# PSUM tenant naming for the layer norms in the fused two-block kernel, with extra Vector-engine waits after rope and index selection

A Trainium2 kernel in raw Bass, reviewed for correctness before it was run.

## The reference

~~~python
import jax, jax.numpy as jnp
from jax import lax
import numpy as np
import math
D_MODEL = 1024
BATCH = 1
SEQ = 256
DEPTH = 1
D_MIX = D_MODEL
D_A = D_MIX // 2
D_B = D_MIX - D_A
HEAD_CH = 64
N_HEADS_A = D_A // HEAD_CH
N_HEADS_B = D_B // HEAD_CH
CONV_A_WIDTH = 3
CONV_B_WIDTH = 31
D_IN = 3 * D_A + 2 * D_B
N_GROUPS = 4
EXPERTS_PER_GROUP = 8
N_EXPERTS = N_GROUPS * EXPERTS_PER_GROUP
TOP_K_IN_GROUP = 2
D_EXPERT = D_MODEL // 2
EPS = 1e-6
def rmsnorm(x, g):
    xf = x.astype(jnp.float32)
    r = lax.rsqrt(jnp.mean(xf * xf, axis=-1, keepdims=True) + EPS)
    return (xf * r).astype(x.dtype) * g
def layernorm(x, g, b):
    xf = x.astype(jnp.float32)
    mu = jnp.mean(xf, axis=-1, keepdims=True)
    var = jnp.mean(jnp.square(xf - mu), axis=-1, keepdims=True)
    return ((xf - mu) * lax.rsqrt(var + EPS)).astype(x.dtype) * g + b
def head_rmsnorm(y, n_heads, gain):
    bsz, s, c = y.shape
    yh = y.reshape(bsz, s, n_heads, c // n_heads).astype(jnp.float32)
    yh = yh * lax.rsqrt(jnp.mean(yh * yh, axis=-1, keepdims=True) + EPS)
    return yh.reshape(bsz, s, c).astype(y.dtype) * gain
def depthwise_conv_centred(u, w):
    k = w.shape[0]
    pad = (k - 1) // 2
    return lax.conv_general_dilated(
        u, w[:, None, :].astype(u.dtype), window_strides=(1,), padding=[(pad, pad)],
        dimension_numbers=("NWC", "WIO", "NWC"), feature_group_count=u.shape[-1])
def mixer_block(h, w_in, conv_a_w, conv_b_w, conv_b_bias, ln_b_g, ln_b_b, beta_a, beta_b, w_out):
    proj = jnp.einsum("bsd,dc->bsc", h, w_in)
    a_in, a_b, a_c, b_val, b_gate = jnp.split(
        proj, [D_A, 2 * D_A, 3 * D_A, 3 * D_A + D_B], axis=-1)
    y_a = a_b * depthwise_conv_centred(a_c * a_in, conv_a_w)
    u = b_val * jax.nn.sigmoid(b_gate)
    u = depthwise_conv_centred(u, conv_b_w) + conv_b_bias
    y_b = jax.nn.silu(layernorm(u, ln_b_g, ln_b_b))
    y = jnp.concatenate([head_rmsnorm(y_a, N_HEADS_A, beta_a),
                         head_rmsnorm(y_b, N_HEADS_B, beta_b)], axis=-1)
    return jnp.einsum("bsc,cd->bsd", y, w_out)
def hierarchical_moe(h, w_route_group, b_route_group, w_route_expert, b_route_expert, w1, w3, w2):
    bsz, s, d = h.shape
    t = h.reshape(bsz * s, d)
    p_group = jax.nn.softmax((t @ w_route_group + b_route_group).astype(jnp.float32), axis=-1)
    g_idx = jnp.argmax(p_group, axis=-1)
    p_sel = jnp.take_along_axis(p_group, g_idx[:, None], axis=1)[:, 0]
    le = (t @ w_route_expert + b_route_expert).astype(jnp.float32)
    le = le.reshape(-1, N_GROUPS, EXPERTS_PER_GROUP)
    le_sel = jnp.take_along_axis(le, g_idx[:, None, None], axis=1)[:, 0]
    p_exp = jax.nn.softmax(le_sel, axis=-1)
    top_v, top_i = lax.top_k(p_exp, TOP_K_IN_GROUP)
    top_w = top_v / jnp.sum(top_v, axis=-1, keepdims=True)
    eid = g_idx[:, None] * EXPERTS_PER_GROUP + top_i
    combine = p_sel[:, None] * jnp.einsum(
        "tk,tke->te", top_w, jax.nn.one_hot(eid, N_EXPERTS, dtype=jnp.float32))
    combine = combine.astype(t.dtype)
    out = jnp.zeros_like(t)
    for e in range(N_EXPERTS):
        act = jax.nn.silu(t @ w1[e]) * (t @ w3[e])
        out = out + combine[:, e:e + 1] * (act @ w2[e])
    return out.reshape(bsz, s, d)
def first_inputs(seed: int = 0) -> dict:
    key = jax.random.key(seed)
    ks = jax.random.split(key, 20)
    f32 = jnp.float32
    nrm = lambda k, shape, scale: jax.random.normal(k, shape, f32) * scale
    L = DEPTH
    return {
        "x": jax.random.normal(ks[0], (BATCH, SEQ, D_MODEL), f32),
        "norm_mix_g": 1.0 + nrm(ks[1], (L, D_MODEL), 0.02),
        "w_in": nrm(ks[2], (L, D_MODEL, D_IN), D_MODEL ** -0.5),
        "conv_a_w": nrm(ks[3], (L, CONV_A_WIDTH, D_A), CONV_A_WIDTH ** -0.5),
        "conv_b_w": nrm(ks[4], (L, CONV_B_WIDTH, D_B), CONV_B_WIDTH ** -0.5),
        "conv_b_bias": nrm(ks[5], (L, D_B), 0.02),
        "ln_b_g": 1.0 + nrm(ks[6], (L, D_B), 0.02),
        "ln_b_b": nrm(ks[7], (L, D_B), 0.02),
        "beta_a": 1.0 + nrm(ks[8], (L, D_A), 0.02),
        "beta_b": 1.0 + nrm(ks[9], (L, D_B), 0.02),
        "w_out": nrm(ks[10], (L, D_MIX, D_MODEL), D_MIX ** -0.5),
        "norm_ffn_g": 1.0 + nrm(ks[11], (L, D_MODEL), 0.02),
        "w_route_group": nrm(ks[12], (L, D_MODEL, N_GROUPS), D_MODEL ** -0.5),
        "b_route_group": nrm(ks[13], (L, N_GROUPS), 0.01),
        "w_route_expert": nrm(ks[14], (L, D_MODEL, N_EXPERTS), D_MODEL ** -0.5),
        "b_route_expert": nrm(ks[15], (L, N_EXPERTS), 0.01),
        "w1": nrm(ks[16], (L, N_EXPERTS, D_MODEL, D_EXPERT), D_MODEL ** -0.5),
        "w3": nrm(ks[17], (L, N_EXPERTS, D_MODEL, D_EXPERT), D_MODEL ** -0.5),
        "w2": nrm(ks[18], (L, N_EXPERTS, D_EXPERT, D_MODEL), D_EXPERT ** -0.5),
        "norm_final_g": 1.0 + nrm(ks[19], (D_MODEL,), 0.02),
    }
def first_block(x, norm_mix_g, w_in, conv_a_w, conv_b_w, conv_b_bias, ln_b_g, ln_b_b,
              beta_a, beta_b, w_out, norm_ffn_g, w_route_group, b_route_group,
              w_route_expert, b_route_expert, w1, w3, w2, norm_final_g):
    for l in range(DEPTH):
        h = rmsnorm(x, norm_mix_g[l])
        x = x + mixer_block(h, w_in[l], conv_a_w[l], conv_b_w[l], conv_b_bias[l],
                            ln_b_g[l], ln_b_b[l], beta_a[l], beta_b[l], w_out[l])
        h = rmsnorm(x, norm_ffn_g[l])
        x = x + hierarchical_moe(h, w_route_group[l], b_route_group[l], w_route_expert[l],
                                 b_route_expert[l], w1[l], w3[l], w2[l])
    return rmsnorm(x, norm_final_g)
DEPTH_2 = 2
CHUNK = 64
HEAD_DIM = 64
H_A = 8
LEFT_CHUNKS = 8
REL_MAX = 256
H_B = 4
H_C = 8
H_IDX = 4
D_IDX = 64
TOPK_MAX = 256
H_X = 4
MEM_LEN = 256
D_FF = -(-8 * D_MODEL // (3 * 256)) * 256
QB = 128
ROPE_THETA = 10000.0
W_A = H_A * HEAD_DIM
W_B = H_B * 2 * HEAD_DIM
W_C = H_C * HEAD_DIM
IN_SPLITS = (W_A, W_A, W_A, W_B, W_B, W_B, W_C, W_C, W_C, H_IDX * D_IDX, D_IDX, H_IDX, 3 * D_MODEL)
N_IN = 3 * W_A + 3 * W_B + 3 * W_C + H_IDX * D_IDX + D_IDX + H_IDX + 3 * D_MODEL
REL_TABLE = CHUNK + REL_MAX
def rmsnorm_2(x, g):
    x32 = x.astype(jnp.float32)
    y = x32 * lax.rsqrt(jnp.mean(x32 * x32, axis=-1, keepdims=True) + EPS)
    return y.astype(x.dtype) * g
def rope_tables(seq):
    pos = jnp.arange(seq, dtype=jnp.float32)
    inv = ROPE_THETA ** (-jnp.arange(0, HEAD_DIM, 2, dtype=jnp.float32) / HEAD_DIM)
    ang = pos[:, None] * inv[None, :]
    return jnp.cos(ang), jnp.sin(ang)
def apply_rope(x, cos, sin):
    extra = x.ndim - 3
    shp = (cos.shape[0],) + (1,) * extra + (cos.shape[1],)
    c = cos.reshape(shp).astype(x.dtype)
    s = sin.reshape(shp).astype(x.dtype)
    x1, x2 = jnp.split(x, 2, axis=-1)
    return jnp.concatenate([x1 * c - x2 * s, x2 * c + x1 * s], axis=-1)
def masked_softmax(scores, mask):
    return jax.nn.softmax(jnp.where(mask, scores.astype(jnp.float32), -jnp.inf), axis=-1)
def chunk_band_attention(q, k, v, rel_bias):
    b, s, h, d = q.shape
    nc = s // CHUNK
    band = LEFT_CHUNKS + 1
    pad = ((0, 0), (LEFT_CHUNKS * CHUNK, 0), (0, 0), (0, 0))
    kp = jnp.pad(k, pad)
    vp = jnp.pad(v, pad)
    i = jnp.arange(CHUNK)[:, None]
    j = jnp.arange(band * CHUNK)[None, :]
    rel = jnp.clip(LEFT_CHUNKS * CHUNK + i - j, -(CHUNK - 1), REL_MAX) + (CHUNK - 1)
    bias = rel_bias[:, rel].astype(jnp.float32)
    key_off = jnp.arange(band * CHUNK) // CHUNK - LEFT_CHUNKS
    scale = d ** -0.5
    def one_chunk(n):
        start = n * CHUNK
        qn = lax.dynamic_slice_in_dim(q, start, CHUNK, axis=1)
        kn = lax.dynamic_slice_in_dim(kp, start, band * CHUNK, axis=1)
        vn = lax.dynamic_slice_in_dim(vp, start, band * CHUNK, axis=1)
        sc = jnp.einsum('bqhd,bkhd->bhqk', qn, kn).astype(jnp.float32) * scale + bias[None]
        valid = (n + key_off >= 0)[None, None, None, :]
        p = masked_softmax(sc, valid).astype(v.dtype)
        return jnp.einsum('bhqk,bkhd->bqhd', p, vn)
    o = lax.map(one_chunk, jnp.arange(nc))
    return o.transpose(1, 0, 2, 3, 4).reshape(b, s, h * d)
def diff_attention(q, k, v, lam, lambda_init, subln):
    b, s, h, _, d = q.shape
    key_chunk = jnp.arange(s) // CHUNK
    scale = d ** -0.5
    def one_block(n):
        qn = lax.dynamic_slice_in_dim(q, n * QB, QB, axis=1)
        sc = jnp.einsum('bqhcd,bkhcd->bhcqk', qn, k).astype(jnp.float32) * scale
        q_chunk = (n * QB + jnp.arange(QB)) // CHUNK
        valid = key_chunk[None, :] <= q_chunk[:, None]
        p = masked_softmax(sc, valid)
        a = p[:, :, 0] - lam * p[:, :, 1]
        return jnp.einsum('bhqk,bkhe->bqhe', a.astype(v.dtype), v)
    o = lax.map(one_block, jnp.arange(s // QB))
    o = o.transpose(1, 0, 2, 3, 4).reshape(b, s, h, 2 * d)
    o = rmsnorm_2(o, subln) * (1.0 - lambda_init)
    return o.reshape(b, s, h * 2 * d)
def dsa_attention(q, k, v, q_idx, k_idx, w_idx, topk):
    b, s, h, d = q.shape
    key_pos = jnp.arange(s)
    gather = jax.vmap(lambda t, idx: t[idx])
    scale = d ** -0.5
    def one_chunk(n):
        start = n * CHUNK
        qn = lax.dynamic_slice_in_dim(q, start, CHUNK, axis=1)
        qi = lax.dynamic_slice_in_dim(q_idx, start, CHUNK, axis=1)
        wi = lax.dynamic_slice_in_dim(w_idx, start, CHUNK, axis=1).astype(jnp.float32)
        logits = jnp.einsum('bqhd,bsd->bqhs', qi, k_idx).astype(jnp.float32) * D_IDX ** -0.5
        score = jnp.einsum('bqhs,bqh->bqs', jax.nn.relu(logits), wi)
        admissible = key_pos < start + CHUNK
        score = jnp.where(admissible[None, None, :], score, -jnp.inf)
        vals, idx = lax.top_k(score, topk)
        valid = jnp.isfinite(vals)
        kg = gather(k, idx)
        vg = gather(v, idx)
        sc = jnp.einsum('bqhd,bqkhd->bhqk', qn, kg).astype(jnp.float32) * scale
        p = masked_softmax(sc, valid[:, None]).astype(v.dtype)
        return jnp.einsum('bhqk,bqkhd->bqhd', p, vg)
    o = lax.map(one_chunk, jnp.arange(s // CHUNK))
    return o.transpose(1, 0, 2, 3, 4).reshape(b, s, h * d)
def memory_cross_attention(hn, mem_n, w_q, w_kv, w_o):
    b, s, _ = hn.shape
    m = mem_n.shape[1]
    q = (hn @ w_q).reshape(b, s, H_X, HEAD_DIM)
    kv = (mem_n @ w_kv).reshape(b, m, 2, H_X, HEAD_DIM)
    sc = jnp.einsum('bqhd,bmhd->bhqm', q, kv[:, :, 0]).astype(jnp.float32) * HEAD_DIM ** -0.5
    p = jax.nn.softmax(sc, axis=-1).astype(hn.dtype)
    o = jnp.einsum('bhqm,bmhd->bqhd', p, kv[:, :, 1]).reshape(b, s, H_X * HEAD_DIM)
    return o @ w_o
def swiglu(hn, w_gu, w_down):
    g, u = jnp.split(hn @ w_gu, 2, axis=-1)
    return (jax.nn.silu(g) * u) @ w_down
def second_inputs(seed: int = 0) -> dict:
    key = jax.random.key(seed)
    ks = jax.random.split(key, 20)
    def normal(k, shape, scale):
        return jax.random.normal(k, shape, jnp.float32) * scale
    def gain(k, shape):
        return 1.0 + normal(k, shape, 0.05)
    return {
        'x': normal(ks[0], (BATCH, SEQ, D_MODEL), 1.0),
        'mem': normal(ks[1], (BATCH, MEM_LEN, D_MODEL), 1.0),
        'norm_mix': gain(ks[2], (DEPTH_2, D_MODEL)),
        'w_in': normal(ks[3], (DEPTH_2, D_MODEL, N_IN), D_MODEL ** -0.5),
        'rel_bias_a': normal(ks[4], (DEPTH_2, H_A, REL_TABLE), 0.5),
        'lambda_vecs': normal(ks[5], (DEPTH_2, 4, HEAD_DIM), 0.1),
        'subln_b': gain(ks[6], (DEPTH_2, 2 * HEAD_DIM)),
        'w_up_a': normal(ks[7], (DEPTH_2, W_A, D_MODEL), W_A ** -0.5),
        'w_up_b': normal(ks[8], (DEPTH_2, W_B, D_MODEL), W_B ** -0.5),
        'w_up_c': normal(ks[9], (DEPTH_2, W_C, D_MODEL), W_C ** -0.5),
        'w_out': normal(ks[10], (DEPTH_2, D_MODEL, D_MODEL), D_MODEL ** -0.5),
        'norm_cross': gain(ks[11], (DEPTH_2, D_MODEL)),
        'w_q_x': normal(ks[12], (DEPTH_2, D_MODEL, H_X * HEAD_DIM), D_MODEL ** -0.5),
        'w_kv_x': normal(ks[13], (DEPTH_2, D_MODEL, 2 * H_X * HEAD_DIM), D_MODEL ** -0.5),
        'w_o_x': normal(ks[14], (DEPTH_2, H_X * HEAD_DIM, D_MODEL), (H_X * HEAD_DIM) ** -0.5),
        'norm_ffn': gain(ks[15], (DEPTH_2, D_MODEL)),
        'w_gu': normal(ks[16], (DEPTH_2, D_MODEL, 2 * D_FF), D_MODEL ** -0.5),
        'w_down': normal(ks[17], (DEPTH_2, D_FF, D_MODEL), D_FF ** -0.5),
        'mem_norm': gain(ks[18], (D_MODEL,)),
        'final_norm': gain(ks[19], (D_MODEL,)),
    }
def second_block(x, mem, norm_mix, w_in, rel_bias_a, lambda_vecs, subln_b, w_up_a, w_up_b, w_up_c,
              w_out, norm_cross, w_q_x, w_kv_x, w_o_x, norm_ffn, w_gu, w_down, mem_norm, final_norm):
    b, s, _ = x.shape
    topk = min(TOPK_MAX, s // 4)
    cos, sin = rope_tables(s)
    offsets = [int(o) for o in np.cumsum(IN_SPLITS)[:-1]]
    mem_n = rmsnorm_2(mem, mem_norm)
    shp_a = (b, s, H_A, HEAD_DIM)
    shp_b = (b, s, H_B, 2, HEAD_DIM)
    shp_c = (b, s, H_C, HEAD_DIM)
    for l in range(DEPTH_2):
        xn = rmsnorm_2(x, norm_mix[l])
        (qa, ka, va, qb, kb, vb, qc, kc, vc, qi, ki, wi, gates) = jnp.split(xn @ w_in[l], offsets, axis=-1)
        o_a = chunk_band_attention(qa.reshape(shp_a), ka.reshape(shp_a), va.reshape(shp_a), rel_bias_a[l])
        lam_init = 0.8 - 0.6 * math.exp(-0.3 * l)
        lv = lambda_vecs[l].astype(jnp.float32)
        lam = jnp.exp(jnp.sum(lv[0] * lv[1])) - jnp.exp(jnp.sum(lv[2] * lv[3])) + lam_init
        o_b = diff_attention(apply_rope(qb.reshape(shp_b), cos, sin), apply_rope(kb.reshape(shp_b), cos, sin),
                             vb.reshape(b, s, H_B, 2 * HEAD_DIM), lam, lam_init, subln_b[l])
        o_c = dsa_attention(apply_rope(qc.reshape(shp_c), cos, sin), apply_rope(kc.reshape(shp_c), cos, sin),
                            vc.reshape(shp_c),
                            apply_rope(qi.reshape(b, s, H_IDX, D_IDX), cos, sin),
                            apply_rope(ki[:, :, None, :], cos, sin)[:, :, 0],
                            wi * H_IDX ** -0.5, topk)
        g = jax.nn.sigmoid(gates).reshape(b, s, 3, D_MODEL)
        y = (g[:, :, 0] * (o_a @ w_up_a[l]) + g[:, :, 1] * (o_b @ w_up_b[l])
             + g[:, :, 2] * (o_c @ w_up_c[l]))
        x = x + y @ w_out[l]
        x = x + memory_cross_attention(rmsnorm_2(x, norm_cross[l]), mem_n, w_q_x[l], w_kv_x[l], w_o_x[l])
        x = x + swiglu(rmsnorm_2(x, norm_ffn[l]), w_gu[l], w_down[l])
    return rmsnorm_2(x, final_norm)
def setup_inputs(seed=0):
    out = dict(first_inputs(seed))
    for name, value in second_inputs(seed + 1).items():
        if name != "x":
            out[name + "_2"] = value
    return out
def reference(
    x, norm_mix_g, w_in, conv_a_w, conv_b_w, conv_b_bias, ln_b_g, ln_b_b, beta_a, beta_b, w_out,
    norm_ffn_g, w_route_group, b_route_group, w_route_expert, b_route_expert, w1, w3, w2,
    norm_final_g, mem_2, norm_mix_2, w_in_2, rel_bias_a_2, lambda_vecs_2, subln_b_2, w_up_a_2,
    w_up_b_2, w_up_c_2, w_out_2, norm_cross_2, w_q_x_2, w_kv_x_2, w_o_x_2, norm_ffn_2, w_gu_2,
    w_down_2, mem_norm_2, final_norm_2,
):
    x = first_block(
        x, norm_mix_g, w_in, conv_a_w, conv_b_w, conv_b_bias, ln_b_g, ln_b_b, beta_a, beta_b,
        w_out, norm_ffn_g, w_route_group, b_route_group, w_route_expert, b_route_expert, w1, w3,
        w2, norm_final_g,
    )
    return second_block(
        x, mem_2, norm_mix_2, w_in_2, rel_bias_a_2, lambda_vecs_2, subln_b_2, w_up_a_2,
        w_up_b_2, w_up_c_2, w_out_2, norm_cross_2, w_q_x_2, w_kv_x_2, w_o_x_2, norm_ffn_2,
        w_gu_2, w_down_2, mem_norm_2, final_norm_2,
    )
_drawn_inputs = setup_inputs
def setup_inputs(seed=0):
    import zlib
    import numpy as np
    out = dict(_drawn_inputs(seed))
    spreads = {}
    factors = {'b_route_group': 8.0, 'b_route_expert': 3.048, 'norm_cross_2': 6.014, 'mem_norm_2': 4.153}
    for name, (base, spread) in spreads.items():
        noise = np.random.default_rng([zlib.crc32(name.encode()), seed]).standard_normal(out[name].shape)
        drawn = base * np.exp(spread * noise) if base else spread * noise
        out[name] = __import__('jax').numpy.asarray(drawn.astype(out[name].dtype))
    for name, factor in factors.items():
        out[name] = (out[name] * factor).astype(out[name].dtype)
    return out
~~~

## The kernel before

This version deadlocked:

~~~text
DeadlockException: Deadlock detected!
simulate(): machine quiescent with 59 timeline(s) still parked — deadlock:
  core 0 I-3061: parked on SemWait { wait: SyncWait { sync_type: semaphore, id: 123, ant_name: Some("sums_done"), wait_mode: sem_ge_imm, wait_value: Some(2), wait_reg: None }, receive_overhead_ns: 8 }
  core 0 I-3063: parked on DeviceAcquire { device: Engine { engine: Activation, component: WAIT_STAGE }, role: OTHER, parts: DeviceParts { mask: 65535, mode: 0 } }
  core 0 I-3065: parked on DeviceAcquire { device: Engine { engine: Activation, component: WAIT_STAGE }, role: OTHER, parts: DeviceParts { mask: 65535, mode: 0 } }
  core 0 I-3067: parked on DeviceAcquire { device: Engine { engine: Activation, component: WAIT_STAGE }, role: OTHER, parts: DeviceParts { mask: 65535, mode: 0 } }
  core 0 I-3069: parked on DeviceAcquire { device: Engine { engine: Activation, component: WAIT_STAGE }, role: OTHER, parts: DeviceParts { mask: 65535, mode: 0 } }
  core 0 I-3071: parked on DeviceAcquire { device: Engine { engine: Activation, component: WAIT_STAGE }, role: OTHER, parts: DeviceParts { mask: 65535, mode: 0 } }
  core 0 I-3073: parked on DeviceAcquire { device: Engine { engine: Activation, component: WAIT_STAGE }, role: OTHER, parts: DeviceParts { mask: 65535, mode: 0 } }
  core 0 I-3075: parked on DeviceAcquire { device: Engine { engine: Activation, component: WAIT_STAGE }, role: OTHER, parts: DeviceParts { mask: 65535, mode: 0 } }
[cut]
~~~

Parts that the change does not touch are left out, as marked.

~~~python
from contextlib import ExitStack
import numpy as np
import concourse.bass as bass
from concourse import mybir
F32 = mybir.dt.float32
I32 = mybir.dt.int32
ALU = mybir.AluOpType
ACT = mybir.ActivationFunctionType
AX = mybir.AxisListType
P = 128
SEQ = 256
D = 1024
KD = D // P
TT = SEQ // P
HALF = 512
D_A = 512
CH = 64
TAPS_A, TAPS_B = 3, 31
PAD_A, PAD_B = 1, 15
EPS = 1e-6
N_GROUPS, PER_GROUP = 4, 8
N_EXPERTS = N_GROUPS * PER_GROUP
PAIRS = N_EXPERTS // 2
D_EXPERT = 512
SLOTS = 64
MAX_PASSES = SEQ // SLOTS
LAYERS = 2
CHUNK = 64
REL = 320
REL_ROW = CHUNK + REL
TOPK = min(256, SEQ // 4)
D_FF = 2816
KF = D_FF // P
SCALE = float(CH) ** -0.5
NEG = -1.0e30
LAYER_LINKS = 124
TAKEN = -3.0e38
RING = 6
PIECE = 4096
DUOS = 4
DUO = 1024
CONST = {}
_at = 0
for _name, _width in (("ident", P), ("mean_model", P), ("mean_mixb", P), ("mean_head", P), ("mean_sub", P),
                      ("rotate", P), ("before", P), ("ones", P), ("cos", SEQ), ("sin", SEQ), ("mask", SEQ),
                      ("iota", SLOTS), ("first", PER_GROUP)):
    CONST[_name] = (_at, _at + _width)
    _at += _width
N_CONST = _at
# ... lines 50 to 65 left out
MIX_PIECES = [("w_in", c) for c in (3, 4, 0, 2, 1)] + [("w_out", 0), ("w_out", 1)]
Q_A, K_A, V_A, Q_B, K_B, V_B, Q_C, K_C, V_C = (("in", 512 * i, 512) for i in range(9))
IDX = ("in", 4608, 324)
GATES = [("in", 4932 + 512 * i, 512) for i in range(6)]
DOWN = [(0, 3), (3, 6), (6, 9), (9, 12), (12, 15), (15, 18), (18, 22)]
LAYER_PIECES = ([Q_A, K_A, V_A, Q_B, K_B, V_B, IDX] + GATES[:4] + [Q_C, K_C, V_C] + GATES[4:]
                + [("up", b) for b in range(3)] + [("out", 0), ("out", 1), ("q_x",), ("kv_x",), ("o_x",)]
                + [("gu", i) for i in range(KF // 2)] + [("down", i) for i in range(len(DOWN))])
N_MIX, N_LAYER = len(MIX_PIECES), len(LAYER_PIECES)
assert N_LAYER % RING == 0
EARLY = (["mem0", "mem1", "x0", "x1", "n_mem", "n_mix"] + [f"win{i}" for i in range(5)]
         + ["ln_mean", "ln_var", "heads0", "heads1", "wout0", "wout1", "n_ffn", "tok0", "tok1", "logits", "rank"])
LATE = ["n_final"]
LAST = ["n_last", "out0", "out1"]
UNITS = ([("A", c, t) for c in range(4) for t in range(TT)] + [("B", c, t) for c in range(4) for t in range(TT)]
         + [("C", c, t) for c in range(4) for t in range(TT)] + [("X", c, t) for c in range(2) for t in range(TT)])
N_UNITS = len(UNITS)
ROPES = ["qb", "kb", "idx", "qc", "kc"]
def attention(first, last, extra):
    steps = []
    for s in range(first, last + 2):
        if s < last:
            steps.append(("scores", s))
        if first <= s - 1 < last:
            steps.append(("turn", s - 1))
        if first <= s - 2 < last:
            steps.append(("apply", s - 2))
        steps += extra.get(s, [])
    return steps
WORK = ([("norm", "mix"), ("lam",), ("proj", 0, "qa"), ("proj", 1, "ka"), ("proj_v", 2, "va"),
         ("proj", 3, "qb"), ("proj", 4, "kb"), ("rope", 0, "qb"), ("proj_v", 5, "vb"), ("rope", 1, "kb"),
         ("index_proj", 6)]
        + [("rope", 2, "idx")]
        + attention(0, 8, {1: [("gates", 7, 0)], 3: [("gates", 8, 1)], 5: [("gates", 9, 2)], 7: [("gates", 10, 3)]})
        + [("index", 0), ("index", 1), ("proj", 11, "qc"), ("proj", 12, "kc"), ("rope", 3, "qc"),
           ("proj_v", 13, "vc"), ("rope", 4, "kc")]
        + attention(8, 24, {12: [("gates", 14, 4)], 18: [("gates", 15, 5)]})
        + [("subln",)] + [("up", 16 + b, b) for b in range(3)]
        + [("out", 19, 0), ("out", 20, 1), ("norm", "cross"), ("cross_q", 21), ("cross_kv", 22)]
        + attention(24, 28, {}) + [("cross_o", 23), ("norm", "ffn")]
        + [("gate_up", 24 + i, i) for i in range(KF // 2)] + [("down",)])
def tenants(work):
    names = []
    for w in work:
        kind = w[0]
        if kind == "norm":
            names.append(f"n_{w[1]}")
        elif kind in ("proj", "proj_v"):
            names.append(f"p_{w[2]}")
        elif kind == "rope":
            names.append(f"r_{w[2]}")
        elif kind == "index_proj":
            names.append("p_idx")
        elif kind == "index":
            names.append(f"i_{w[1]}")
        elif kind == "gates":
            names.append(f"g_{w[2]}")
        elif kind == "scores":
            names.append(f"u_{w[1]}")
        elif kind == "subln":
            names.append("subln")
        elif kind == "up":
            names += [f"up_{w[2]}_0", f"up_{w[2]}_1"]
        elif kind == "out":
            names.append(f"out_{w[2]}")
        elif kind == "cross_q":
            names.append("xq")
        elif kind == "cross_kv":
            names.append("xkv")
        elif kind == "cross_o":
            names += ["xo_0", "xo_1"]
        elif kind == "gate_up":
            names.append(f"gu_{w[2]}")
        elif kind == "down":
            names += ["dn_0", "dn_1"]
    return names
class Duos:
    def __init__(self):
        self.before = [0] * DUOS
        self.at = {}
        self.per_layer = [0] * DUOS
        self.turn = 0
    def add(self, names, repeat=1):
        start = list(self.before)
        for name in names:
            d = self.turn % DUOS
            self.turn += 1
            self.at[name] = (d, self.before[d])
            self.before[d] += 1
        if repeat > 1:
            self.per_layer = [b - a for a, b in zip(start, self.before)]
            self.before = [b + (repeat - 1) * n for b, n in zip(self.before, self.per_layer)]
def build(nc, x, mem, cst, vec1, vec2, relpad, w_in, w_out, w1, w3, w2, w_in_2, w_up_a, w_up_b, w_up_c,
          w_out_2, w_q_x, w_kv_x, w_o_x, w_gu, w_down, out):
    duos = Duos()
    duos.add(EARLY)
    duos.add(LATE)
    duos.add(tenants(WORK), LAYERS)
    duos.add(LAST)
    with ExitStack() as ctx:
        def sb(name, shape, dt=F32):
            return ctx.enter_context(nc.sbuf_tensor(name, shape, dt))
        def sem(name):
            return ctx.enter_context(nc.semaphore(name))
        psum = ctx.enter_context(nc.psum_tensor("psum", [P, DUOS, DUO], F32))
        ring = sb("ring", [P, RING, PIECE])
        xT = sb("xT", [P, KD, SEQ])
        hT = sb("hT", [P, KD, SEQ])
        sq = sb("sq", [P, KD, SEQ])
        consts = sb("consts", [P, N_CONST])
        memT = sb("memT", [P, KD, SEQ])
# ... lines 177 to 199 left out
        def g1(name):
            a, b = VEC1[name]
            return v1[:, a:b]
        def g2(name):
            a, b = VEC2[name]
            return v2[:, a:b]
        ident = c("ident")
        def view(t, at, *dims):
            n = int(np.prod(dims))
            ap = t[:, at:at + n]
            if len(dims) == 2:
                return ap.rearrange("p (a b) -> p a b", a=dims[0])
# ... lines 212 to 246 left out
        def small(*dims):
            n = int(np.prod(dims))
            at = used[0]
            used[0] += n
            assert used[0] <= 1024
            return view(route, at, *dims) if len(dims) > 1 else route[:, at:at + n]
        G, E = N_GROUPS, PER_GROUP
        logit = small(TT, G + N_EXPERTS)
# ... lines 255 to 335 left out
        def _(sp):
# ... lines 337 to 348 left out
            def load_pair(q, n):
                for at, done, src, k in ((0, w1_done, w1_v, KD), (2, w3_done, w3_v, KD), (4, w2_done, w2_v, 4)):
                    sp.wait_ge(done, n + 1)
                    for e in range(2):
                        sp.dma_start(view(ring[:, at + e, :], 0, k, PIECE // k),
                                     src[bass.ds(q * 2 + e, 1)].rearrange("a p k n -> (a p) k n")
                                     ).then_inc(moe_full[at + e], 16)
            done_piece(sp, N_MIX - 1)
            with sp.Fori(0, PAIRS) as q:
# ... lines 358 to 409 left out
        def _(pe):
            mm = pe.matmul
            def transpose_tokens(names, src):
                for half, name in enumerate(names):
# ... lines 414 to 419 left out
                    last.then_inc(turned, 1)
            def sums(name, mean, source, chunks, l=0):
                enter(pe, name, l)
                for k in range(chunks):
# ... lines 424 to 445 left out
            for i in range(5):
                project(i, f"win{i}", hT)
            pe.wait_ge(conv_ready, 1)
            sums("ln_mean", c("mean_mixb"), cb, 4)
            pe.wait_ge(sq_ready, 3)
            sums("ln_var", c("mean_mixb"), sq, 4)
            pe.wait_ge(sq_ready, 4)
            for half in range(2):
                name = f"heads{half}"
                enter(pe, name)
                for k in range(4):
                    last = mm(view(duo(name), 0, 4, SEQ)[:, k, :], c("mean_head"), sq[:, half * 4 + k, :],
                              start=True, stop=True)
                last.then_inc(sums_done, 1)
# ... lines 460 to 462 left out
            pe.wait_ge(sq_ready, 5)
            sums("n_ffn", c("mean_model"), sq, KD)
            pe.wait_ge(h_ready, 3)
            enter(pe, "tok0")
            enter(pe, "tok1")
            for half in range(2):
                to = duo(f"tok{half}")
                for k in range(KD):
                    last = pe.transpose(to[:, k * P:(k + 1) * P], hT[:, k, half * P:(half + 1) * P], ident)
                last.then_inc(turned, 1)
            enter(pe, "logits")
            wr = view(g1("route_w"), 0, KD, N_GROUPS + N_EXPERTS)
            for t in range(TT):
                for k in range(KD):
                    last = mm(view(duo("logits"), 0, TT, N_GROUPS + N_EXPERTS)[:, t, :], hT[:, k, t * P:(t + 1) * P],
                              wr[:, k, :], start=(k == 0), stop=(k == KD - 1))
            last.then_inc(logits_done, 1)
# ... lines 480 to 492 left out
            with pe.Fori(0, n_pass) as p:
                with pe.Fori(0, PAIRS) as q:
# ... lines 495 to 505 left out
                    pe.wait_ge(xs_ready, n * 2 + 2)
                    for at, bank, done in ((0, 0, w1_done), (2, 1, w3_done)):
                        for e in range(2):
                            pe.wait_ge(moe_full[at + e], n * 16 + 16)
                        for k in range(KD):
                            for e in range(2):
                                rows = slice(e * SLOTS, (e + 1) * SLOTS)
                                last = mm(psum[rows, 1, bank * 512:bank * 512 + 512], xs[:, k, rows],
                                          view(ring[:, at + e, :], 0, KD, D_EXPERT)[:, k, :],
                                          start=(k == 0), stop=(k == KD - 1), skip_group_check=True)
                        last.then_inc(done, 1)
# ... lines 517 to 528 left out
                                          view(ring[:, 4 + e, :], 0, 4, D)[:, f, half * 512:half * 512 + 512],
                                          start=(f == 0), stop=(f == 3), skip_group_check=True)
                    last.then_inc(w2_done, 1)
                    pe.wait_ge(ysb_ready, n + 1)
                    for half, d in enumerate((0, 3)):
                        for k in range(4):
                            kk = half * 4 + k
                            last = mm(view(psum[:, d, :], 0, 4, SEQ)[:, k, :], ysb[:, kk * P:(kk + 1) * P], selwT,
                                      start=True, stop=True)
                        last.then_inc(scat_done, 1)
            pe.wait_ge(scat_added, n_pass * (2 * PAIRS) + 2)
            pe.wait_ge(sq_ready, 6)
            sums("n_final", c("mean_model"), sq, KD)
            with pe.Fori(0, LAYERS) as l:
                NORMS, SUMS_AT = 3, 4
                norm_no = 0
                for w in WORK:
                    kind = w[0]
                    if kind == "norm":
                        at = {"mix": 0, "cross": 2, "ffn": 3}[w[1]]
                        pe.wait_ge(sq_ready, l * 4 + 6 + at + 1)
                        sums(f"n_{w[1]}", c("mean_model"), sq, KD, l)
                        pe.wait_ge(h_ready, l * 3 + 4 + norm_no + 1)
                        norm_no += 1
                    elif kind == "proj":
                        project(N_MIX + w[1], f"p_{w[2]}", hT, l)
                    elif kind == "proj_v":
                        i, name = N_MIX + w[1], f"p_{w[2]}"
                        arrived(pe, i, l)
                        enter(pe, name, l)
                        wv = view(slot_of(i), 0, KD, HALF)
                        for t in range(TT):
                            for k in range(KD):
                                last = mm(duo(name)[:, t * 512:(t + 1) * 512], hT[:, k, t * P:(t + 1) * P], wv[:, k, :],
                                          start=(k == 0), stop=(k == KD - 1))
                        last.then_inc(piece_done, 1)
                    elif kind == "index_proj":
                        i = N_MIX + w[1]
                        arrived(pe, i, l)
                        enter(pe, "p_idx", l)
                        wx = view(slot_of(i), 0, KD, 324)
                        to = duo("p_idx")
                        for o in range(2):
                            for k in range(KD):
                                mm(to[:, o * SEQ:(o + 1) * SEQ], wx[:, k, o * P:(o + 1) * P], hT[:, k, :],
                                   start=(k == 0), stop=(k == KD - 1))
                        for half in range(2):
                            for k in range(KD):
                                mm(to[half * 64:half * 64 + 64, 512:512 + SEQ], wx[:, k, 256:320], hT[:, k, :],
                                   start=(k == 0), stop=(k == KD - 1))
                        for t in range(TT):
                            for k in range(KD):
                                last = mm(to[:, 768 + 4 * t:772 + 4 * t], hT[:, k, t * P:(t + 1) * P], wx[:, k, 320:324],
                                          start=(k == 0), stop=(k == KD - 1))
                        last.then_inc(piece_done, 1)
# ... lines 584 to 591 left out
                    elif kind == "index":
                        t = w[1]
                        nk = P * (t + 1)
                        name = f"i_{t}"
                        pe.wait_ge(rope_ready, l * 5 + 3)
                        enter(pe, name, l)
                        for h in range(4):
# ... lines 599 to 603 left out
                    elif kind == "gates":
                        project(N_MIX + w[1], f"g_{w[2]}", hT, l)
                    elif kind == "scores":
                        u = w[1]
# ... lines 608 to 610 left out
                        elif u == 8:
                            pe.wait_ge(rope_ready, l * 5 + 2)
                        elif u == 16:
                            pe.wait_ge(rope_ready, l * 5 + 5)
                        elif u == 24:
                            freed(pe, "xkv", l)
# ... lines 617 to 622 left out
                    elif kind == "turn":
                        u = w[1]
                        ukind, cc, qt, nk, _, _ = unit_aps(u)
                        pe.wait_ge(probs_ready, l * N_UNITS + u + 1)
                        at = 0
                        for r in range(1 if ukind == "B" else 2):
                            for kt in range(nk // P):
                                last = pe.transpose(duo(f"u_{u}")[:, at * P:(at + 1) * P],
                                                    probs[:, u % 3, r, kt * P:(kt + 1) * P], ident)
                                at += 1
                        last.then_inc(probsT_done, 1)
                    elif kind == "apply":
# ... lines 635 to 643 left out
                        else:
                            v = vx if ukind == "X" else vals[:, 0]
                            for r in range(2):
                                for kt in range(nt):
                                    at = r * nt + kt
                                    last = mm(to[64 * r:64 * r + 64, 512:512 + P],
                                              v[:, kt, (2 * cc + r) * CH:(2 * cc + r + 1) * CH],
                                              probsT[:, u % 2, at * P:(at + 1) * P],
                                              start=(kt == 0), stop=(kt == nt - 1))
                        last.then_inc(attn_done, 1)
# ... lines 654 to 731 left out
            pe.wait_ge(sq_ready, 6 + 4 * LAYERS + 1)
            sums("n_last", c("mean_model"), sq, KD)
            pe.wait_ge(h_ready, 4 + 3 * LAYERS + 1)
            for t in range(TT):
                enter(pe, f"out{t}")
                for k in range(KD):
                    last = pe.transpose(duo(f"out{t}")[:, k * P:(k + 1) * P], hT[:, k, t * P:(t + 1) * P], ident)
                last.then_inc(turned, 1)
        @block.scalar
        def _(act_e):
# ... lines 742 to 751 left out
            for half in range(2):
                act_e.wait_ge(turned, half + 1)
                copy(hT[:, half * 4:half * 4 + 4, :], view(duo(f"mem{half}"), 0, 4, SEQ)).then_inc(free_of(f"mem{half}"), 1)
            freed(act_e, "mem0")
            freed(act_e, "mem1")
            f(sq[:], hT[:], ACT.Square).then_inc(sq_ready, 1)
            for half in range(2):
                act_e.wait_ge(turned, half + 3)
                copy(xT[:, half * 4:half * 4 + 4, :], view(duo(f"x{half}"), 0, 4, SEQ)).then_inc(free_of(f"x{half}"), 1)
            act_e.wait_ge(pad_ready, 3)
            root("n_mem", 1).then_inc(std_ready, 1)
            freed(act_e, "x0")
            freed(act_e, "x1")
            f(sq[:], xT[:], ACT.Square).then_inc(sq_ready, 1)
            act_e.wait_ge(h_ready, 1)
            root("n_mix", 2).then_inc(std_ready, 1)
# ... lines 768 to 775 left out
            act_e.wait_ge(centred, 1)
            f(sq[:, 0:4], cb, ACT.Square).then_inc(sq_ready, 1)
            root("ln_var", 4).then_inc(std_ready, 1)
            act_e.wait_ge(yb_raw, 1)
# ... lines 780 to 783 left out
            act_e.wait_ge(conv_a_ready, 1)
            f(sq[:], yT, ACT.Square).then_inc(sq_ready, 1)
            for half in range(2):
                act_e.wait_ge(sums_done, 5 + half)
# ... lines 788 to 790 left out
            freed(act_e, "wout1")
            f(sq[:], xT[:], ACT.Square).then_inc(sq_ready, 1)
            root("n_ffn", 7).then_inc(std_ready, 1)
            for t in range(TT):
# ... lines 795 to 801 left out
            n_pass = act_e.value_load(passes[0:1, 0:1], min_val=1, max_val=MAX_PASSES)
            with act_e.Fori(0, n_pass) as p:
                with act_e.Fori(0, PAIRS) as q:
                    n = p * PAIRS + q
                    act_e.wait_ge(gathered, n + 1)
                    copy(xs, view(psum[:, 0, :], 0, KD, P)).then_inc(xs_ready, 1)
                    copy(selwT, psum[:, 3, 0:SEQ]).then_inc(xs_ready, 1)
                    act_e.wait_ge(w1_done, n + 2)
                    f(silu1, psum[:, 1, 0:512], ACT.Silu).then_inc(silu1_ready, 1)
                    act_e.wait_ge(hidT_done, n + 1)
                    copy(hidT, view(psum[:, 3, 512:1024], 0, 4, P)).then_inc(hidT_ready, 1)
                    act_e.wait_ge(w2_done, n + 2)
                    copy(ysb, psum[:, 2, :]).then_inc(ysb_ready, 1)
            act_e.wait_ge(scat_added, n_pass * (2 * PAIRS) + 2)
            f(sq[:], xT[:], ACT.Square).then_inc(sq_ready, 1)
            root("n_final", 8).then_inc(std_ready, 1)
            with act_e.Fori(0, LAYERS) as l:
                norm_no = 0
                for w in WORK:
                    kind = w[0]
                    if kind == "norm":
                        name = f"n_{w[1]}"
                        if w[1] == "mix":
                            act_e.wait_ge(x_ready, l + 1)
                        elif w[1] == "cross":
                            freed(act_e, "out_0", l)
                            freed(act_e, "out_1", l)
                        else:
                            freed(act_e, "xo_0", l)
                            freed(act_e, "xo_1", l)
                        f(sq[:], xT[:], ACT.Square).then_inc(sq_ready, 1)
                        act_e.wait_ge(h_ready, l * 3 + 4 + norm_no)
                        norm_no += 1
                        root(name, 8 + {"mix": 0, "cross": 2, "ffn": 3}[w[1]] + 1, l, 4).then_inc(std_ready, 1)
                    elif kind == "lam":
                        act_e.wait_ge(lam_dot, l + 1)
                        f(lam[:, 0:2], lam[:, 0:2], ACT.Exp).then_inc(lam_exp, 1)
                    elif kind == "proj":
                        done_piece(act_e, N_MIX + w[1], l)
                        name = w[2]
                        copy(heads[name], view(duo(f"p_{name}"), 0, 4, SEQ)).then_inc(free_of(f"p_{name}"), 1)
                    elif kind == "proj_v":
                        done_piece(act_e, N_MIX + w[1], l)
# ... lines 845 to 874 left out
                    elif kind == "index":
# ... lines 876 to 878 left out
                        if t:
                            act_e.wait_ge(selneg_ready, l * 2 + t)
                        f(relu[:, :, 0:nk], view(duo(f"i_{t}"), 0, 4, SEQ)[:, :, 0:nk], ACT.Relu, scale=SCALE
                          ).then_inc(relu_ready, 1)
                    elif kind == "subln":
                        freed(act_e, "u_15", l)
                        act_e.wait_ge(rope_ready, l * 5 + 5)
                        f(sq[:, 0:4], outs[:, 1], ACT.Square).then_inc(sq_ready, 1)
                        act_e.wait_ge(sums_done, l * 4 + 8 + 2)
                        f(sq[:, 4:8], view(duo("subln"), 0, 4, SEQ), ACT.Sqrt, bias=eps[:]).then_inc(std_ready, 1)
                    elif kind == "cross_q":
                        done_piece(act_e, N_MIX + w[1], l)
# ... lines 891 to 901 left out
            act_e.wait_ge(x_ready, LAYERS + 1)
            f(sq[:], xT[:], ACT.Square).then_inc(sq_ready, 1)
            root("n_last", 8 + 4 * LAYERS + 1).then_inc(std_ready, 1)
            for t in range(TT):
# ... lines 906 to 908 left out
        def _(v):
            chain = Chain(v, dve_chain)
            link = chain.link
            def wide(ap, shape):
                return ap.broadcast_to(shape)
            def norm(name, std_no, src, gain, dst, l=0, per=0):
                v.wait_ge(std_ready, l * per + std_no)
                link(v.reciprocal(rstd[:], std[:]))
# ... lines 917 to 980 left out
            for half in range(2):
                done_piece(v, 5 + half)
                part = xT[:, half * 4:half * 4 + 4, :]
                v.tensor_tensor(part, part, view(duo(f"wout{half}"), 0, 4, SEQ), ALU.add).then_inc(free_of(f"wout{half}"), 1)
            norm("n_ffn", 6, xT, g1("norm_ffn"), hT)
            v.wait_ge(logits_done, 1)
            nl = G + N_EXPERTS
# ... lines 988 to 1049 left out
            with v.Fori(0, n_pass) as p:
                with v.Fori(0, PAIRS) as q:
# ... lines 1052 to 1055 left out
                    v.wait_ge(silu1_ready, n + 1)
                    v.wait_ge(w3_done, n + 2)
                    v.tensor_tensor(hid, silu1, psum[:, 1, 512:1024], ALU.mult).then_inc(hid_ready, 1)
                    for half, d in enumerate((0, 3)):
                        v.wait_ge(scat_done, n * 2 + half + 1)
                        part = xT[:, half * 4:half * 4 + 4, :]
                        v.tensor_tensor(part, part, view(psum[:, d, :], 0, 4, SEQ), ALU.add).then_inc(scat_added, 1)
                v.tensor_scalar(rank, rank, -float(SLOTS), None, ALU.add).then_inc(shifted, 1)
                v.wait_ge(shifted, p + 1)
            v.wait_ge(scat_added, n_pass * (2 * PAIRS) + 2)
            norm("n_final", 7, xT, g1("norm_final"), xT)
            v.wait_ge(h_ready, 4)
            v.sem_inc(x_ready, 1)
            with v.Fori(0, LAYERS) as l:
                chain = Chain(v, layer_chain, LAYER_LINKS, l)
                link = chain.link
                for w in WORK:
                    kind = w[0]
                    if kind == "norm":
                        if w[1] == "mix":
                            v.wait_ge(vec2_in, l * 32 + 32)
                        norm(f"n_{w[1]}", 7 + {"mix": 0, "cross": 2, "ffn": 3}[w[1]] + 1, xT, g2(f"norm_{w[1]}"), hT, l, 4)
                    elif kind == "lam":
                        lv = view(g2("lambda"), 0, 2, 2, CH)
                        dots = view(score, 0, 2, CH)
                        link(v.tensor_tensor(dots, lv[:, :, 0, :], lv[:, :, 1, :], ALU.mult))
                        v.tensor_reduce(lam[:, 0:2], dots, AX.X, ALU.add).then_inc(lam_dot, 1)
                        link(v.memset(win[0:CHUNK, :, 0:CHUNK], NEG))
                        link(v.tensor_tensor(lam[:, 3:4], g2("subln"), g2("one_less"), ALU.mult))
                        v.wait_ge(lam_exp, l + 1)
                        link(v.tensor_tensor(lam[:, 2:3], lam[:, 1:2], lam[:, 0:1], ALU.subtract))
                        link(v.tensor_tensor(lam[:, 2:3], lam[:, 2:3], g2("lam_init"), ALU.subtract))
                    elif kind == "rope":
                        r, name = w[1], w[2]
                        k = 3 if name == "idx" else 4
                        v.wait_ge(rot_done, l * 5 + r + 1)
                        v.tensor_tensor(sq[:, 0:k], view(duo(f"r_{name}"), 0, 4, SEQ)[:, 0:k],
                                        c("sin").unsqueeze(1).broadcast_to([P, k, SEQ]), ALU.mult
                                        ).then_inc(free_of(f"r_{name}"), 1)
                        freed(v, f"r_{name}", l)
                        v.wait_ge(cos_ready, l * 5 + r + 1)
                        v.tensor_tensor(heads[name][:, 0:k], heads[name][:, 0:k], sq[:, 0:k], ALU.add
                                        ).then_inc(rope_ready, 1)
                    elif kind == "index_proj":
                        done_piece(v, N_MIX + w[1], l)
                        v.wait_ge(idx_raw, l + 1)
                        v.tensor_scalar(wi[:].rearrange("p t h -> p (t h)"), duo("p_idx")[:, 768:776], 0.5, None,
                                        ALU.mult).then_inc(free_of("p_idx"), 1)
                    elif kind == "scores":
                        u = w[1]
                        ukind, cc, qt, nk, _, _ = unit_aps(u)
                        v.wait_ge(scores_done, l * N_UNITS + u + 1)
                        if u >= 3:
                            v.wait_ge(probsT_done, l * N_UNITS + u - 2)
                        s, d = probs[:, u % 3, :, 0:nk], view(duo(f"u_{u}"), 0, 2, 512)[:, :, 0:nk]
                        if ukind == "X":
                            link(v.tensor_scalar(s, d, SCALE, None, ALU.mult))
                        else:
                            if ukind == "A":
                                add = win[:, 2 * cc:2 * cc + 2, nk - 1::-1] if nk == SEQ else win[:, 2 * cc:2 * cc + 2, nk - 1::-1]
                            elif ukind == "B":
                                add = c("mask")[:, SEQ - nk:SEQ].unsqueeze(1).broadcast_to([P, 2, nk])
                            else:
                                if u == 16:
                                    v.wait_ge(selneg_ready, l * 2 + 2)
                                add = selneg[:, qt, 0:nk].unsqueeze(1).broadcast_to([P, 2, nk])
                            link(v.scalar_tensor_tensor(s, d, SCALE, add, ALU.mult, ALU.add))
# ... lines 1123 to 1133 left out
                                                   probs[:, u % 3, 1, 0:nk], ALU.mult, ALU.add).then_inc(probs_ready, 1)
                        else:
                            s = probs[:, u % 3, :, 0:nk]
                            v.tensor_tensor(s, s, st[:, 4:6].unsqueeze(2).broadcast_to([P, 2, nk]), ALU.mult
                                            ).then_inc(probs_ready, 1)
                    elif kind == "index":
                        t = w[1]
                        nk = P * (t + 1)
                        v.wait_ge(relu_ready, l * 2 + t + 1)
                        v.sem_inc(free_of(f"i_{t}"), 1)
                        sc = score[:, 0:nk]
                        for h in range(4):
                            add = c("mask")[:, SEQ - nk:SEQ] if h == 0 else sc
                            link(v.scalar_tensor_tensor(sc, relu[:, (h % 2) * 2 + h // 2, 0:nk], wi[:, t, h:h + 1], add,
                                                        ALU.mult, ALU.add))
                        for _ in range(TOPK // 8):
                            v.sem_inc(held, 1)
                            link(v.max(top8[:], sc))
                            v.sem_inc(held, 1)
                            link(v.match_replace(sc, top8[:], sc, TAKEN))
                        v.tensor_scalar(selneg[:, t, 0:nk], sc, TAKEN / 3, NEG, ALU.is_gt, ALU.mult).then_inc(selneg_ready, 1)
                    elif kind == "subln":
                        v.wait_ge(std_ready, l * 4 + 7 + 2)
                        v.sem_inc(free_of("subln"), 1)
                        link(v.reciprocal(sq[:, 4:8], sq[:, 4:8]))
                        v.scalar_tensor_tensor(outs[:, 1], outs[:, 1], lam[:, 3:4], sq[:, 4:8], ALU.mult, ALU.mult
                                               ).then_inc(subln_ready, 1)
                    elif kind == "up":
                        b = w[2]
                        done_piece(v, N_MIX + w[1], l)
                        if b == 0:
                            freed(v, "g_5", l)
                        for half in range(2):
                            name = f"up_{b}_{half}"
                            y = hT[:, half * 4:half * 4 + 4, :]
                            term = y if b == 0 else sq[:, half * 4:half * 4 + 4, :]
                            v.tensor_tensor(term, view(duo(name), 0, 4, SEQ),
                                            gates[:, 8 * b + 4 * half:8 * b + 4 * half + 4, :], ALU.mult
                                            ).then_inc(free_of(name), 1)
                            freed(v, name, l)
                            if b:
                                ins = v.tensor_tensor(y, y, term, ALU.add)
                                if b == 2 and half == 1:
# ... lines 1177 to 1179 left out
                    elif kind in ("out", "cross_o"):
                        done_piece(v, N_MIX + w[1], l)
                        for half in ([w[2]] if kind == "out" else range(2)):
                            name = f"out_{half}" if kind == "out" else f"xo_{half}"
                            part = xT[:, half * 4:half * 4 + 4, :]
                            v.tensor_tensor(part, part, view(duo(name), 0, 4, SEQ), ALU.add).then_inc(free_of(name), 1)
                    elif kind == "gate_up":
# ... lines 1187 to 1190 left out
                    elif kind == "down":
                        done_piece(v, N_MIX + N_LAYER - 1, l)
                        v.tensor_tensor(xT[:, 0:4], xT[:, 0:4], view(duo("dn_0"), 0, 4, SEQ), ALU.add
                                        ).then_inc(free_of("dn_0"), 1)
                        freed(v, "dn_0", l)
                        v.tensor_tensor(xT[:, 4:8], xT[:, 4:8], view(duo("dn_1"), 0, 4, SEQ), ALU.add).then_inc(x_ready, 1)
                        v.wait_ge(x_ready, l + 2)
                        v.sem_inc(free_of("dn_1"), 1)
                chain.close()
            chain = Chain(v, last_chain)
            link = chain.link
            norm("n_last", 7 + 4 * LAYERS + 1, xT, g1("last_norm"), hT)
        @block.gpsimd
        def _(pool):
# ... lines 1205 to 1211 left out
def constants():
# ... lines 1213 to 1215 left out
    out["ident"] = np.eye(P, dtype=f)
    out["mean_model"] = np.full((P, P), 1.0 / D, f)
    out["mean_mixb"] = np.full((P, P), 1.0 / D_A, f)
    out["mean_head"] = (p[:, None] // CH == p[None] // CH).astype(f) / CH
# ... lines 1220 to 1235 left out
def kernel(x, norm_mix_g, w_in, conv_a_w, conv_b_w, conv_b_bias, ln_b_g, ln_b_b, beta_a, beta_b, w_out,
# ... lines 1237 to 1272 left out
    args = [nc.dram_tensor(n, a.shape, mybir.dt.from_np(a.dtype), kind="ExternalInput").ap() for n, a in arrays.items()]
    out = nc.dram_tensor("out", (1, SEQ, D), F32, kind="ExternalOutput").ap()
# ... lines 1275 to 1277 left out
~~~

## The change

The kernel hands out four PSUM "duos" round-robin by name, and each name carries the free count its tenant must wait for. The change gives the norms of the layer loop names of their own (`l_mix`, `l_cross`, `l_ffn`), so they no longer share dictionary entries with the first block's `n_mix` and `n_ffn`, and it asserts that names are unique. It also makes the Vector engine wait for its own last rope add and its own `selneg` write before going on, so that scratch is reused only after the earlier instruction has finished.

~~~diff
--- before.py
+++ after.py
@@ -108,9 +108,9 @@
     names = []
     for w in work:
         kind = w[0]
         if kind == "norm":
-            names.append(f"n_{w[1]}")
+            names.append(f"l_{w[1]}")
         elif kind in ("proj", "proj_v"):
             names.append(f"p_{w[2]}")
         elif kind == "rope":
             names.append(f"r_{w[2]}")
@@ -147,8 +147,9 @@
         self.turn = 0
     def add(self, names, repeat=1):
         start = list(self.before)
         for name in names:
+            assert name not in self.at, name
             d = self.turn % DUOS
             self.turn += 1
             self.at[name] = (d, self.before[d])
             self.before[d] += 1
@@ -546,9 +547,9 @@
                     kind = w[0]
                     if kind == "norm":
                         at = {"mix": 0, "cross": 2, "ffn": 3}[w[1]]
                         pe.wait_ge(sq_ready, l * 4 + 6 + at + 1)
-                        sums(f"n_{w[1]}", c("mean_model"), sq, KD, l)
+                        sums(f"l_{w[1]}", c("mean_model"), sq, KD, l)
                         pe.wait_ge(h_ready, l * 3 + 4 + norm_no + 1)
                         norm_no += 1
                     elif kind == "proj":
                         project(N_MIX + w[1], f"p_{w[2]}", hT, l)
@@ -819,9 +820,9 @@
                 norm_no = 0
                 for w in WORK:
                     kind = w[0]
                     if kind == "norm":
-                        name = f"n_{w[1]}"
+                        name = f"l_{w[1]}"
                         if w[1] == "mix":
                             act_e.wait_ge(x_ready, l + 1)
                         elif w[1] == "cross":
                             freed(act_e, "out_0", l)
@@ -1073,9 +1074,9 @@
                     kind = w[0]
                     if kind == "norm":
                         if w[1] == "mix":
                             v.wait_ge(vec2_in, l * 32 + 32)
-                        norm(f"n_{w[1]}", 7 + {"mix": 0, "cross": 2, "ffn": 3}[w[1]] + 1, xT, g2(f"norm_{w[1]}"), hT, l, 4)
+                        norm(f"l_{w[1]}", 7 + {"mix": 0, "cross": 2, "ffn": 3}[w[1]] + 1, xT, g2(f"norm_{w[1]}"), hT, l, 4)
                     elif kind == "lam":
                         lv = view(g2("lambda"), 0, 2, 2, CH)
                         dots = view(score, 0, 2, CH)
                         link(v.tensor_tensor(dots, lv[:, :, 0, :], lv[:, :, 1, :], ALU.mult))
@@ -1095,8 +1096,9 @@
                         freed(v, f"r_{name}", l)
                         v.wait_ge(cos_ready, l * 5 + r + 1)
                         v.tensor_tensor(heads[name][:, 0:k], heads[name][:, 0:k], sq[:, 0:k], ALU.add
                                         ).then_inc(rope_ready, 1)
+                        v.wait_ge(rope_ready, l * 5 + r + 1)
                     elif kind == "index_proj":
                         done_piece(v, N_MIX + w[1], l)
                         v.wait_ge(idx_raw, l + 1)
                         v.tensor_scalar(wi[:].rearrange("p t h -> p (t h)"), duo("p_idx")[:, 768:776], 0.5, None,
@@ -1151,8 +1153,9 @@
                             link(v.max(top8[:], sc))
                             v.sem_inc(held, 1)
                             link(v.match_replace(sc, top8[:], sc, TAKEN))
                         v.tensor_scalar(selneg[:, t, 0:nk], sc, TAKEN / 3, NEG, ALU.is_gt, ALU.mult).then_inc(selneg_ready, 1)
+                        v.wait_ge(selneg_ready, l * 2 + t + 1)
                     elif kind == "subln":
                         v.wait_ge(std_ready, l * 4 + 7 + 2)
                         v.sem_inc(free_of("subln"), 1)
                         link(v.reciprocal(sq[:, 4:8], sq[:, 4:8]))
~~~

## The check

The check is the build for the chip, then a run in the instruction-level simulator with its race detector on. The run must end, and the outputs must be finite and agree with the reference within bounds. The ways it can end:

A. it passes
B. a data race: two accesses to the same memory (SBUF, PSUM or DRAM) that nothing orders, a PSUM bank conflict among them
C. a semaphore race: a wait that different increments can meet, or an increment or clear that is not ordered with a wait and can change what the wait sees
D. deadlock or hang: instructions wait on each other for ever, whether the build finds the cycle, the simulator stops, or the run times out
E. NaN or inf turns up in an output or on the way
F. wrong values: finite, but they differ from the reference by more than the check allows
G. a read of memory that was never written or still holds another tile's data, or an access out of bounds
H. the build refuses the kernel: no space, an operand or instruction that the hardware rules do not allow, or a check of the builder such as low-precision accumulation
I. the chip stops the program with an error

## The review, before the run

**Cause of the old stop.** `Duos.add` stored `self.at[name]`, and the layer tenants overwrote the early `n_mix` and `n_ffn`. PE's early `enter` for `n_mix` then waited on a free count from the layer loop. ACT therefore stuck at `sums_done` >= 2, which is the printed wait. The rename reaches every visible user: `tenants`, PE `sums(f"l_...")`, the ACT `name` used by `root`, and DVE `norm(f"l_...")`. A hidden use of `n_cross` would be a KeyError at build. None is visible.

**New assert.** EARLY has 22 names, LATE 1, a layer 80, LAST 3. `out_0` differs from `out0`, and `p_idx`, `r_idx` and `i_0` all differ. No name repeats.

**Duo counts.** After EARLY and LATE the counts are 6, 6, 6, 5. `l_mix` takes duo 3 with 5 before it, and `tok1` supplies the fifth free. A layer's 80 tenants give 20 per duo, so `l * per_layer` is consistent. `n_last` then falls on duo 3.

**Order of duo reuse.** The tenant four places earlier is always released by work PE has already issued:
- `u_3` follows `u_0`, whose apply is in step 2.
- `g_1` follows `u_1`, whose apply comes just before it.
- `u_12` follows `u_8`, whose apply is in step 10.
- `g_5` follows `u_15`; `u_27` follows `xkv`.

No cycle appears.

**Semaphore counts.**
- `sq_ready`: 6 before the layers, then mix 7, subln 8, cross 9, ffn 10. This matches `l * 4 + 6 + at + 1`; the last is 15.
- `sums_done`: 8 before (`heads` adds two), then 9 to 12; the last is 17.
- `std_ready`: 7 before, then 8 to 11; the last is 16.
- `h_ready`: 4 before, three per layer; the last wait is 11.
- `x_ready`: one `sem_inc` after `n_final`, one per `down`. ACT's `l + 1` and DVE's `l + 2` fit.

**Added waits.** Rope indices 0 to 4 occur in WORK order, so `rope_ready` >= `l * 5 + r + 1` is met by the add just issued. `selneg_ready` >= `l * 2 + t + 1` is likewise self-met. Neither can block. The rope wait closes a real reuse: the add reads `sq[:, 0:k]` and the next rope writes it. `link` calls are unchanged, so the `LAYER_LINKS` total is unchanged.

**`sq`.** PE's norm sums precede the rope writes through `std_ready`. ACT's subln Square waits for `rope_ready` `l * 5 + 5`. ACT's cross Square waits for `out_0` and `out_1` to be freed, which follow the last `up` adds.

**`hT` and `xT`.** `up_0` overwrites `hT` only after `freed(v, "g_5", l)`, and `g_5` is the last projection of that `hT`. `xT` updates sit between piece completions and the next norm.

**`probs`.** Slot `u % 3` waits for `probsT_done` `u - 2`, which is the transposes of unit u-3. `st` is reused across units behind the linked first operation of the next unit.

**PSUM banks.** Interleaved MoE groups use partitions 0-63 and 64-127, so the start flags clear different quadrants, as the Trainium skill's PSUM page requires. Transposes use bank 0 of a unit's duo and apply uses bank 1. The `p_idx` groups in one bank run one after another.

**Numerics.** Unselected keys stay above `TAKEN / 3` and get `NEG`; taken ones get 0. First-chunk rows have exactly 64 admissible keys for `TOPK` 64. The reversed `win` slice and the memset of `win[0:CHUNK, :, 0:CHUNK]` give the right chunk mask.

**Least trust.** Nothing after the early `n_mix` root had run in the prior version. The seam from MoE scratch and ring slots into the layer loop, the reloads of `vec2` and `win` for layer 1, and the `down` accumulation over seven pieces are all out of view. `down` keeps several groups open per bank, so its start flags matter. A scratch race at the seam is the likeliest failure.

A 0.43, B 0.19, C 0.05, D 0.12, E 0.03, F 0.10, G 0.03, H 0.04, I 0.01

Forecast: A

## The result

The version passed the check.

## Why

**The names decide the stop.** `Duos.add` keeps one entry per name. EARLY and LATE hold 23 tenants. The early `n_mix` is at turn 5, so it belongs on duo 1 with one tenant before it. In the old version the layer tenant of the same name, at turn 23, overwrote that entry with duo 3 and five before it.

The releases on duo 3 come from `x1`, `win1`, `ln_mean`, `wout0` and `tok1`. In PE's code the early `n_mix` sums come first, and the matmuls of `win1` through `tok1` come after. PE would thus wait at `n_mix` for a fifth release that depends on `tok1`, later in its own stream. ACT stays at `root("n_mix", 2)`, which is the printed wait on `sums_done` with `wait_value: Some(2)`.

The body of `enter` and PE's call of the early `n_mix` sums are left out, so the wait and its place before `win0` are inferred. Even so, the message agrees. The added waits and the assert release nothing, so the rename is the only part of the change that could lift the stop.

**The rename had to reach every user.** `names.append(f"l_{w[1]}")`, PE's `sums(f"l_{w[1]}", ...)`, ACT's `name = f"l_{w[1]}"` and DVE's `norm(f"l_{w[1]}", ...)` agree. If ACT alone had kept `n_mix`, `root` would have read duo 1 while PE wrote duo 3. The new `assert name not in self.at, name` also covers `n_ffn`, whose early entry was overwritten in the same way.

**Counts per layer.** A layer has 80 tenants, 20 on each duo, so adding `per_layer` for each trip keeps names on their duos. `sums_done` is 8 before the loop and grows by four per layer; `n_last` waits for 17. `sq_ready` goes from 6 to 14, and `n_last` waits for 15.

**PE's order inside attention.** Four duos suffice because apply lags scores by two steps. `u_3` takes the duo of `u_0`, and the apply of unit 0 is issued one step earlier. With a lag of three, `scores` 3 would precede the apply of unit 0 in PE's stream and would wait on it for ever (not run).

**The added waits.** Rope `r` of layer `l` makes `rope_ready` reach `l * 5 + r + 1`, the value that is waited for. A constant one higher would stop DVE on its own next rope. The wait keeps the add's read of `sq[:, 0:k]` ahead of the next rope's write. `v.wait_ge(selneg_ready, l * 2 + t + 1)` makes DVE wait for its own read of `score`. In the printed lines the next writes of `score` were ordered already: ACT waits for `selneg_ready` before the second `relu`, whose `relu_ready` DVE waits for, and DVE waits for `l * 2 + 2` at `u == 16`, before `dots` in the next layer's `lam`.

**Scratch across engines.** ACT's subln Square overwrites `sq` only after `act_e.wait_ge(rope_ready, l * 5 + 5)`. The cross Square waits for `out_0` and `out_1` to be freed. From unit 3 of a layer on, slot `u % 3` of `probs` is rewritten only after `probsT_done` shows that unit `u - 3` was transposed; the first three units have no such wait.

**What is not settled.** No run has the rename without the two waits, so whether the race detector would have objected is not run. The earlier version stopped before the layer loop. The left-out lines, PE's part of `down` among them, are vouched for only by the pass. Other routings, and so other values of `n_pass`, are not run.

## On a chip

The Trainium skill's page "ScalarE: Activation LUTs" gives a measured `Exp` error of up to 165 ULP for inputs in [1, 2), and nothing shown says whether the simulator reproduces it. This kernel makes discrete choices by comparing values (expert routing and the `TOPK` selection), so a near-tie could fall the other way on a chip. No chip run is shown.

## The review in hindsight

The forecast was right. The deciding step was "The rename reaches every visible user", together with the check that no name repeats and the tenant counts of 6, 6, 6, 5 and then 20 per duo. With the overwrite that the review names as the cause, those explain why the printed stop is lifted and show that the new names sit on consistent duos. The step that both waits are "self-met" then ruled out a new stop in the changed lines.

Two points were loose. The review says PE waited on "a free count from the layer loop". The count of five on duo 3 came from the layer tenant's entry, but the fifth release belongs to early `tok1`, which PE issues after `n_mix`. Counting `x1`, `win1`, `ln_mean`, `wout0`, `tok1` would have made the cycle explicit.

The review also showed that the `selneg_ready` wait cannot block without saying what it protects. It covers the read of `score`, which the next `index` trip writes, but in the printed lines ACT's `act_e.wait_ge(selneg_ready, l * 2 + t)` and the wait at `u == 16` already gave that order.

The remaining doubt about the seam into the layer loop and `down` was reasonable, since PE's `down` and much of the seam are left out and the earlier run had not reached them.

## What to carry to other kernels

When slots and their wait counts are looked up by name, a repeated name can silently give an earlier user the slot and count of a later one; assert uniqueness where names are entered, and follow a rename through every engine's stream. To explain such a stop, compute the entry that the waiter really reads, then find where the matching release stands in program order. When an engine waits on its own semaphore for the instruction it has just issued, check that the value equals the count after that instruction's increment, on every trip.
